# A change to a kernel

A Trainium2 kernel in raw Bass. Each change is traced through the code before it is run; then its result is given, and at the end why.

## The inputs

From the reference program:

~~~python
D_MODEL = 1024
BATCH = 1
SEQ = 1024
DEPTH = 2
DEC_BATCH = 8
DEC_SEQ = 1
PAST_LEN = 8192
PAGE_SIZE = 128
N_EVEN = (DEPTH + 1) // 2
N_ODD = DEPTH // 2
S5_WIDTH = D_MODEL // 2
S5_GROUP = 16
S5_GROUPS = S5_WIDTH // S5_GROUP
S5_STATE = 64
MLA_HEADS = 16
MLA_NOPE = 64
MLA_ROPE = 32
MLA_V = 64
MLA_Q_LORA = 384
MLA_KV_LORA = 256
MLA_THETA = 10000.0
MLA_SCALE = 1.0 / math.sqrt(MLA_NOPE + MLA_ROPE)
SWA_HEADS = 16
SWA_KV_HEADS = 4
SWA_HD = 64
SWA_GQ = SWA_HEADS // SWA_KV_HEADS
WINDOW = 128
ROT_DIM = SWA_HD // 4
ROPE_THETA = 500000.0
SWA_SCALE = 1.0 / math.sqrt(SWA_HD)
D_FF = 2816
CONV_W = 3
EPS = 1e-6
NEG = -1e30
Q_BLOCK = 128
EVEN_IN = S5_WIDTH + MLA_Q_LORA + MLA_KV_LORA + MLA_ROPE
EVEN_MIX = S5_WIDTH + MLA_HEADS * MLA_V
ODD_IN = (SWA_HEADS + 2 * SWA_KV_HEADS) * SWA_HD
ODD_MIX = SWA_HEADS * SWA_HD
kernel_name = 'hybrid_s5_mla_swa_convffn_step'
~~~

The reference program's inputs, by name, type and shape:

~~~text
x_prompt: float32 [1, 1024, 1024]
x_sample: float32 [8, 1, 1024]
page_table: int32 [8, 64]
state_s5_re: float32 [1, 8, 32, 64]
state_s5_im: float32 [1, 8, 32, 64]
cache_mla_ckv: float32 [1, 640, 128, 256]
cache_mla_krope: float32 [1, 640, 128, 32]
cache_swa_k: float32 [1, 8, 128, 4, 64]
cache_swa_v: float32 [1, 8, 128, 4, 64]
state_ffn_conv: float32 [2, 8, 2, 2816]
norm_mix: float32 [2, 1024]
norm_ffn: float32 [2, 1024]
final_norm: float32 [1024]
e_w_in: float32 [1, 1024, 1184]
e_s5_lam_re: float32 [1, 32, 64]
e_s5_lam_im: float32 [1, 32, 64]
e_s5_log_dt: float32 [1, 32]
e_s5_b_re: float32 [1, 32, 64, 16]
e_s5_b_im: float32 [1, 32, 64, 16]
e_s5_c_re: float32 [1, 32, 16, 64]
e_s5_c_im: float32 [1, 32, 16, 64]
e_s5_d: float32 [1, 512]
e_s5_w_glu: float32 [1, 512, 512]
e_s5_b_glu: float32 [1, 512]
e_q_norm: float32 [1, 384]
e_w_uq: float32 [1, 384, 16, 96]
e_kv_norm: float32 [1, 256]
e_w_uk: float32 [1, 256, 16, 64]
e_w_uv: float32 [1, 256, 16, 64]
e_w_out: float32 [1, 1536, 1024]
o_w_in: float32 [1, 1024, 1536]
o_sinks: float32 [1, 16]
o_w_out: float32 [1, 1024, 1024]
f_w_gate: float32 [2, 1024, 2816]
f_w_up: float32 [2, 1024, 2816]
f_conv_w: float32 [2, 3, 2816]
f_conv_b: float32 [2, 2816]
f_w_down: float32 [2, 2816, 1024]
~~~

## The kernel

This version passes the check below. Parts that the changes do not touch are left out, as marked.

~~~python
import math
from contextlib import ExitStack
import numpy as np
import concourse.bass as bass
from concourse import mybir
F32 = mybir.dt.float32
F32R = mybir.dt.float32r
I32 = mybir.dt.int32
ALU = mybir.AluOpType
ACT = mybir.ActivationFunctionType
AX = mybir.AxisListType.X
P = 128
D = 1024
KD = D // P
T = 1024
NS = 8
NT = T + NS
TT = NT // 3
QB = T // P
# ... lines 20 to 29 left out
NOPE, ROPE, DV = 64, 32, 64
# ... lines 31 to 35 left out
MLA_SCALE = 1.0 / float(np.sqrt(NOPE + ROPE))
# ... lines 37 to 40 left out
        self.eng, self.sem, self.n, self.local = eng, sem, start, 0
    def mark(self, ins):
        self.n = self.n + 1
        self.local += 1
        ins.then_inc(self.sem, 1)
    def settle(self):
        self.eng.wait_ge(self.sem, self.n)
    def link(self, ins):
        self.mark(ins)
        self.settle()
# ... lines 51 to 58 left out
        self.nc, self.ones = nc, ones
# ... lines 60 to 85 left out
    def products(self, pe, s, n, kc, x_hi, x_lo, before=()):
# ... lines 87 to 99 left out
def build(nc, A, O):
    with ExitStack() as outer:
        def scope(ctx):
            def sb(name, shape, dt=F32):
                return ctx.enter_context(nc.sbuf_tensor("sb_" + name, shape, dt))
            def ps(name, shape, dt=F32):
                return ctx.enter_context(nc.psum_tensor("ps_" + name, shape, dt))
            return sb, ps
        def sem(name):
            return outer.enter_context(nc.semaphore(name))
        osb, _ = scope(outer)
        const_in = sem("const_in")
        ones = osb("ones", [P, P])
        slabs = Slabs(nc, osb, sem, ones)
        ident = osb("ident", [P, P])
        swap16 = osb("swap16", [P, P])
# ... lines 116 to 125 left out
        dve_chain, act_chain, pool_chain = sem("dve_chain"), sem("act_chain"), sem("pool_chain")
        chain_at = {"dve": 0, "act": 0, "pool": 0}
        V = nc.vector
# ... lines 129 to 133 left out
            def _(sp):
                sp.dma_start(ident[:, :], A["ident"]).then_inc(const_in, 16)
                sp.dma_start(swap16[:, :], A["swap16"]).then_inc(const_in, 16)
                sp.dma_start(gains[:, :], A["gains"]).then_inc(const_in, 16)
                sp.dma_start(gq[:, :], A["gq"]).then_inc(const_in, 16)
                sp.wait_ge(const_in, CONST_LOADS * 16)
            @block.vector
            def _(dve):
                nc.vector.memset(ones[:, :], 1.0)
                nc.vector.memset(eps[:, :], EPS)
                for s in range(2):
                    dve.sem_inc(slabs.split_done[s], 1)
                    dve.sem_inc(slabs.mm_done[s], 1)
                    dve.sem_inc(slabs.free[s], 1)
        v3 = lambda ap: ap.rearrange("p (a b) -> p a b", a=3)
# ... lines 149 to 201 left out
        dtv, mag, mag4, zr, zi, den, am, v1, v2, lr, th, va = (vec[:, q, :] for q in range(12))
# ... lines 203 to 206 left out
        with ExitStack() as ctx:
# ... lines 208 to 224 left out
            with nc.Block() as block:
# ... lines 226 to 242 left out
                def _(pool):
                    with pool.Fori(0, 5) as i:
                        for s in range(2):
                            slabs.split(pool, s, i + n0, KD)
# ... lines 247 to 266 left out
                def _(act):
# ... lines 268 to 287 left out
                    for i, (r, width) in enumerate(((q_r, QL), (kv_r, KVL))):
                        for t in range(3):
                            act.wait_ge(lat_sum, 3 * i + t + 1)
                            nc.scalar.activation(r[:, thirds[t]], tot(t), ACT.Sqrt, scale=1.0 / width,
                                                 bias=eps[:, 0:1]).then_inc(lat_root, 1)
                @block.vector
                def _(dve):
# ... lines 295 to 323 left out
                    def double(j, n0, n1):
# ... lines 325 to 327 left out
                        c0, s0 = tab[:, 0, :, n0:n1], tab[:, 1, :, n0:n1]
# ... lines 329 to 340 left out
                    def scale(i, r, c0, cols, g0):
# ... lines 342 to 382 left out
        zsb, _ = scope(mid)
        mix5 = zsb("mix5", [P, 4, NT])
        with ExitStack() as ctx:
# ... lines 386 to 391 left out
            hh = late("s5_hh", [P, 2, 2, 4, NC5 + 4])
# ... lines 393 to 406 left out
            s_done, s_read, h_done = sem("s5_s_done"), sem("s5_s_read"), sem("s5_h_done")
# ... lines 408 to 410 left out
            with nc.Block() as block:
                @block.sync
                def _(sp):
                    for dst, src in ((bw[:, :, :, :], "s5_b"), (cw[:, :, :, :], "s5_c"),
                                     (dskip[:, :], "s5_d"), (h0[:, :, :, :], "s5_h0")):
                        sp.dma_start(dst, A[src]).then_inc(par_in, 16)
                    sp.wait_ge(hs_done, 1)
                    store(sp, O["s5_s"].rearrange("r p s n -> p r s n"), hs[:, :, :, :])
                    sp.wait_ge(fin_done, 1)
                    store(sp, O["s5_p"].rearrange("r p s -> p r s"), sp_out[:, :, :])
                    sp.wait_ge(out_sem, stores[0])
                @block.tensor
                def _(pe):
                    MM = nc.tensor.matmul
# ... lines 425 to 435 left out
                    for l in range(1, LC):
                        b0 = (0, 6, 4, 6)[l]
# ... lines 438 to 473 left out
                    def local(q):
                        b0 = 4 + 2 * (q % 2)
# ... lines 476 to 484 left out
                    def carried(q):
                        b0 = 4 + 2 * (q % 2)
# ... lines 487 to 514 left out
                def _(act):
# ... lines 516 to 521 left out
                    for l in range(1, LC):
                        b0 = (0, 6, 4, 6)[l]
# ... lines 524 to 526 left out
                    for q in range(4):
                        b0 = 4 + 2 * (q % 2)
# ... lines 529 to 537 left out
                def _(dve):
# ... lines 539 to 560 left out
                    pr, pi = (lambda e: pw[:, 0, e, :]), (lambda e: pw[:, 1, e, :])
# ... lines 562 to 578 left out
                    over = lambda ap, n: ap.unsqueeze(1).broadcast_to((P, n, NTILE5, 32))
# ... lines 580 to 611 left out
                    c0, c1 = over(czw[:, 0], 4), over(czw[:, 1], 4)
# ... lines 613 to 628 left out
                    for q in range(4):
# ... lines 630 to 632 left out
                        dve.wait_ge(s_done, q + 1)
# ... lines 634 to 665 left out
                        V.tensor_copy(last[:, :, 4 * q:4 * q + 4], hh[:, q % 2, :, :, NC5 + 3])
                    b8 = lambda v: v.unsqueeze(2).broadcast_to((P, NTILE5, NS))
                    for r, (zs, zo, a0, a1, op) in enumerate(((zr, zi, ar, ai, ALU.subtract), (zi, zr, ai, ar, ALU.add))):
# ... lines 669 to 674 left out
                        tt(hs[:, r], x8[:, 0], x8[:, 2], ALU.add)
                    ts(nhi[:, :, :], hs[:, 1], -1.0, None, ALU.mult)
                    dve.sem_inc(hs_done, 1)
                    for r, (a0, a1, op) in enumerate(((zr, zi, ALU.subtract), (zi, zr, ALU.add))):
                        V.tensor_tensor(v1, last[:, 0, :], a0, ALU.mult)
                        tt(v2, last[:, 1, :], a1, ALU.mult)
                        tt(sp_out[:, r, :], v1, v2, op)
                    dve.sem_inc(fin_done, 1)
                    chain_at["dve"] = ch.n
        with ExitStack() as ctx:
# ... lines 685 to 687 left out
            w_in, mm_done, gate_done = sem("glu_w_in"), sem("glu_mm_done"), sem("glu_gate_done")
            with nc.Block() as block:
                @block.sync
                def _(sp):
                    sp.dma_start(wg[:, :, :, :], A["s5_wglu"].rearrange("m p k c -> p m k c")).then_inc(w_in, 16)
                    sp.dma_start(bg[:, :], A["s5_bglu"]).then_inc(w_in, 16)
                @block.tensor
                def _(pe):
                    pe.wait_ge(w_in, 32)
                    for m in range(4):
                        if m >= 2:
                            pe.wait_ge(gate_done, m - 1)
                        for t in range(3):
                            for k in range(4):
                                last_mm = nc.tensor.matmul(out[:, m % 2, t, 0:TT], wg[:, m, k, :],
                                                           mix5[:, k, t * TT:(t + 1) * TT], start=k == 0, stop=k == 3)
                        last_mm.then_inc(mm_done, 1)
                @block.scalar
                def _(act):
                    act.wait_ge(w_in, 32)
                    for m in range(4):
                        act.wait_ge(mm_done, m + 1)
                        nc.scalar.activation(gate[:, m, :].rearrange("p (a b) -> p a b", a=3), out[:, m % 2, :, 0:TT],
                                             ACT.Sigmoid, bias=bg[:, m:m + 1]).then_inc(gate_done, 1)
                @block.vector
                def _(dve):
                    dve.wait_ge(mm_done, 4)
                    for m in range(4):
                        dve.wait_ge(gate_done, m + 1)
                        nc.vector.tensor_tensor(mix5[:, m, :], mix5[:, m, :], gate[:, m, :], ALU.mult)
        mixa = zsb("mixa", [P, 8, NT])
        qs = zsb("mla_qs", [NOPE + ROPE, H, NS])
        sel = zsb("dec_sel", [P, H])
        wukT = z[0:NOPE, 0:4, :].rearrange("p a t -> p (a t)")[:, 0:H * KVL].rearrange("p (h c) -> p h c", h=H)
        wuv = slabs.raw.rearrange("p s k m -> p s (k m)")
        dec_w_in, pages_in = sem("dec_w_in"), sem("dec_pages_in")
        rotary = ExitStack()
        outer.enter_context(rotary)
        rot = rotary.enter_context(nc.sbuf_tensor("sb_rot_mla", [P, 2, NT], F32))
        rot_in = sem("rot_in")
        HG, QK = 4, NOPE + ROPE
        with ExitStack() as ctx:
# ... lines 730 to 760 stand in the diff
                    sp.dma_start(mask[:, :, :], A["masks"]).then_inc(mask_in, 16)
                    sp.dma_start(rot[:, :, :], A["rot_mla"]).then_inc(rot_in, 16)
                    with sp.Fori(0, 4) as gi:
# ... lines 764 to 993 stand in the diff
        NCH, CP = 8, 8
        NQ = CP // 4
        SLOTS = 4
        CW = KVL + ROPE
        HP = 32
        with ExitStack() as ctx:
            sb, ps = scope(ctx)
            page_row = sb("dec_page_row", [1, NS * PAGES], I32)
            ql, qr4 = sb("dec_ql", [P, 2, NS, H]), sb("dec_qr4", [P, NS, H])
            qc, qd = sb("dec_qc", [P, 2, HP]), sb("dec_qd", [P, 4, HP])
            cn = sb("dec_cn", [P, 2, NS, H])
            ck = sb("dec_ck", [P, SLOTS, CP, CW])
            kr = sb("dec_kr", [P, 2, CP, ROPE])
            kT = sb("dec_kT", [P, NQ, P])
            cT = sb("dec_cT", [P, NQ, 2, 4, P])
            prob, probT = sb("dec_prob", [P, 2, NQ * P]), sb("dec_probT", [P, 2, NQ * P])
            m_all, l_all, o_all = sb("dec_m", [P, NS]), sb("dec_l", [P, NS]), sb("dec_o", [P, NS, KVL])
            cmax, mnew = sb("dec_cmax", [P, 1]), sb("dec_mnew", [P, 1])
            nbias, drop, decay, rs = (sb("dec_" + n, [P, 2]) for n in ("nbias", "drop", "decay", "rs"))
# ... lines 1013 to 1017 left out
            kr_done, q_ready, mx_done = sem("dec_kr_done"), sem("dec_q_ready"), sem("dec_mx")
            ta_ev, td_ev = sem("dec_ta_ev"), sem("dec_td_ev")
            s_done = sem("dec_s")
            p_done, pt_done, o_ev = sem("dec_p"), sem("dec_pt"), sem("dec_o_ev")
            pt_ev = sem("dec_pt_ev")
            pv_done = sem("dec_pv")
            t_done = sem("dec_t")
            batches = []
            for c in range(NCH):
                batches.append((c, None, 0))
                batches += [(c, q, half) for q in range(NQ) for half in range(2)]
            NB = len(batches)
            assert NB % 4 == 0
            index = batches.index
            V = nc.vector
            def previous(n, c, before):
                return (n, c - 1) if c else None if before is None else (before, NCH - 1)
            with nc.Block() as block:
                @block.sync
                def _(sp):
                    sp.dma_start(page_row[:, :], A["pages"].rearrange("(o n) p -> o (n p)", o=1)).then_inc(pages_in, 16)
                    sp.wait_ge(pages_in, 16)
                    with sp.Fori(0, NS) as n:
                        for c in range(NCH):
                            sp.wait_ge(pv_done, n * NCH + (c + 1))
                            _, numbers = nc.values_load_multi_w_load_instructions(
                                page_row[0:1, bass.ds(n * PAGES + c * CP, CP)], engines=[mybir.EngineType.SP],
                                min_val=0, max_val=POOL_PAGES - 1,
                                skip_runtime_bounds_check_because="page numbers name pages of the pool")
                            for pg, page in enumerate(numbers):
                                sp.dma_start(ck[:, c % SLOTS, pg, :], A["cache"][bass.ds(page, 1)].rearrange("a s c -> s (a c)")
                                             ).then_inc(page_in[(c % SLOTS) * NQ + pg // 4], 16)
                @block.tensor
                def _(pe):
                    MM = nc.tensor.matmul
                    pe.sem_inc(pv_done, 4)
# ... lines 1054 to 1071 left out
                    def turn(n, c, q):
                        if q is None:
                            pe.wait_ge(kr_done, n * NCH + (c + 1))
                        for half in range(1 if q is None else 2):
                            b = index((c, q, half))
                            pe.wait_ge([ta_ev, td_ev][b % 2], n * (NB // 2) + (b // 2 + 1))
# ... lines 1078 to 1081 left out
                            m.then_inc(t_done, 1)
                    def scores(n, c, q):
                        if q == 0:
                            b = index((c, None, 0))
                            pe.wait_ge([ta_ev, td_ev][b % 2], n * (NB // 2) + (b // 2 + 3))
# ... lines 1087 to 1089 left out
                        for half in range(2):
                            b = index((c, q, half))
                            pe.wait_ge([ta_ev, td_ev][b % 2], n * (NB // 2) + (b // 2 + 3))
# ... lines 1093 to 1098 left out
                        m.then_inc(s_done, 1)
# ... lines 1100 to 1105 left out
                    def values(n, c):
                        pe.wait_ge(pt_ev, n * NCH + (c + 2))
                        pe.wait_ge(o_ev, n * NCH + (c + 2))
                        for q in range(NQ):
                            for k in range(4):
                                m = MM(bank[HP * k:HP * (k + 1), 6, 0:KVL], probT[:, c % 2, q * P + HP * k:q * P + HP * (k + 1)],
                                       ck[:, c % SLOTS, 4 * q + k, 0:KVL], start=q == 0, stop=q == NQ - 1)
                        m.then_inc(pv_done, 1)
# ... lines 1114 to 1131 left out
                    nc.tensor.transpose(bank[0:NS, 7, 0:P], m_all[:, :], ident[:, :]).then_inc(pe_i, 1)
                    pe.wait_ge(dve_i, 4)
                    nc.tensor.transpose(bank[:, 5, 0:NS], top.rearrange("p a h -> p (a h)"), ident[0:NS, 0:NS]).then_inc(pe_i, 1)
# ... lines 1135 to 1148 left out
                def _(pool):
                    one = ones[:, 0:ROPE].unsqueeze(1).broadcast_to((P, CP, ROPE))
                    with pool.Fori(0, NS) as n:
                        for c in range(NCH):
                            for quad in range(NQ):
                                pool.wait_ge(page_in[(c % SLOTS) * NQ + quad], n * 128 + (c // SLOTS + 1) * 64)
                            pool.wait_ge(s_done, n * NCH * NQ + (c * NQ + 1))
                            nc.gpsimd.tensor_tensor(kr[:, c % 2], ck[:, c % SLOTS, :, KVL:CW], one, ALU.mult).then_inc(kr_done, 1)
                def read_out(eng, copy, n, parity, c, q, sem_ev):
                    for half in range(1 if q is None else 2):
# ... lines 1159 to 1161 left out
                        eng.wait_ge(t_done, n * NB + (b + 1))
                        eng.wait_ge(s_done, n * NCH * NQ + (c * NQ + (4 if q is None else q + 3)))
                        dst = kT[:, :, :] if q is None else cT[:, q, half, :, :]
                        copy(dst, bank[:, b % 4, 0:(NQ if q is None else 4) * P].rearrange("p (a b) -> p a b", b=P)).then_inc(sem_ev, 1)
                @block.scalar
                def _(act):
                    act.sem_inc(ta_ev, 2)
                    act.sem_inc(p_done, 2)
                    act.sem_inc(pt_ev, 1)
                    def exponential(n, c):
                        act.wait_ge(mx_done, n * NCH + (c + 1))
# ... lines 1173 to 1175 left out
                        nc.scalar.activation(prob[:, c % 2, :], bank[:, 4 + c % 2, 0:NQ * P], ACT.Exp, scale=MLA_SCALE,
                                             bias=nbias[:, k], accum_out=rs[:, k])
                        nc.scalar.activation(decay[:, k], drop[:, k], ACT.Exp, scale=MLA_SCALE).then_inc(p_done, 1)
                    def turned_probs(n, c):
                        act.wait_ge(pt_done, n * NCH + (c + 3))
                        act.wait_ge(pv_done, n * NCH + (c + 3))
# ... lines 1182 to 1201 left out
                def _(dve):
# ... lines 1203 to 1223 left out
                    def queries(n):
                        dve.wait_ge(s_done, n * NCH * NQ + 4)
                        V.tensor_copy(qc[:, :, 0:H], ql[:, :, bass.ds(n, 1), :].rearrange("p c o h -> p c (o h)"))
                        for j in range(4):
                            m = V.tensor_copy(qd[32 * j:32 * j + 32, j:j + 1, 0:H], qr4[32 * j:32 * j + 32, bass.ds(n, 1), :])
                        m.then_inc(q_ready, 1)
                    def maximum(n, c):
# ... lines 1231 to 1238 left out
                    def outputs(n, c):
# ... lines 1240 to 1302 left out
        def ffn_sp(sp, layer, n):
            sp.dma_start(taps[:, :, :], A["f_taps"][layer]).then_inc(ffn_small_in, 16)
            sp.dma_start(past[:, :, :, :], A["f_past"][layer]).then_inc(ffn_small_in, 16)
            c0 = 0
            for gs in GROUPS:
# ... lines 1308 to 1316 left out
                n, c0 = n + gs + KD // 2, c0 + gs
# ... lines 1318 to 1360 left out
        def ffn_dve(dve, ch, layer, n, x, last):
# ... lines 1362 to 1366 left out
            c0 = 0
            for grp, gs in enumerate(GROUPS):
# ... lines 1369 to 1414 left out
                n, c0 = n + KD // 2, c0 + gs
# ... lines 1416 to 1494 left out
                def _(pool):
                    out_pool(pool, 3, n_out)
                    ffn_pool(pool, n_ffn)
                    with pool.Fori(0, 6) as i:
                        for s in range(2):
                            slabs.split(pool, s, i + n_in, KD)
# ... lines 1501 to 1570 left out
        with ExitStack() as ctx:
# ... lines 1572 to 1597 left out
            UN = len(units)
# ... lines 1599 to 1693 left out
                    def turned(i, j):
                        act.wait_ge(t_done, i * 2 * UN + (2 * j + 5))
                        act.wait_ge(pv_done, i * UN + (j + 1))
                        nc.scalar.copy(probT[:, j % 2, 0, :], bank[:, 4, :]).then_inc(ta_ev, 1)
                    def outputs(i, j):
                        s, p, half = units[j]
                        c0 = 4 * p + 2 * half
                        act.wait_ge(pv_done, i * UN + (j + 3))
                        nc.scalar.copy(mix1[:, c0:c0 + 2, bass.ds(i * 2 * P + s * P, P)],
                                       bank[:, 6 + j % 2, 0:2 * P].rearrange("p (a q) -> p a q", a=2)).then_inc(o_ev, 1)
# ... lines 1704 to 1740 left out
                    def normalise(i, j):
                        q = j % 2
                        dve.wait_ge(exp_done, i * UN + (j + 3))
                        ch.link(V.tensor_tensor(den[:, q, :], rs[:, q, :], es[:, q, :], ALU.add))
                        ch.link(V.reciprocal(rinv[:, q, :], den[:, q, :]))
                        for a in range(4):
                            m = V.tensor_scalar(prob[:, q, a, :], prob[:, q, a, :], rinv[:, q, a:a + 1], None, ALU.mult)
                        m.then_inc(prob_done, 1)
                    def turned(i, j):
                        dve.wait_ge(t_done, i * 2 * UN + (2 * j + 6))
                        dve.wait_ge(pv_done, i * UN + (j + 1))
                        V.tensor_copy(probT[:, j % 2, 1, :], bank[:, 5, :]).then_inc(td_ev, 1)
# ... lines 1753 to 1784 left out
                def _(sp):
                    sp.dma_start(vc[:, :, :, :], A["swa_v"]).then_inc(in1, 16)
# ... lines 1787 to 1819 left out
                def _(act):
                    act.wait_ge(dv1, 4)
                    for buf in (s_sb, pn, es1):
                        m = nc.scalar.activation(buf[:, :], buf[:, :], ACT.Exp)
                    m.then_inc(ac1, 1)
# ... lines 1825 to 1892 left out
                def _(pool):
                    out_pool(pool, 2, n_out)
                    ffn_pool(pool, n_ffn)
# ... lines 1896 to 1906 left out
                def _(act):
                    out_parts(act, src1[0], 0, n_out)
                    out_parts(act, src1[1], 1, n_out)
                    out_norm_act(act, 3, n_out + 4, gain_of(3))
                    norm_roots(act, 3, tot, D)
                    ffn_act(act, 1, n_ffn)
                    out_norm_act(act, 4, n_end - 4, None)
                    norm_roots(act, 4, end, D)
# ... lines 1915 to 1942 left out
    half = width // 2
# ... lines 1944 to 2023 left out
    R = {k: np.asarray(r["out_" + k]) for k in outs}
# ... lines 2025 to 2038 left out
~~~

## The check

Each version is built for the chip and then run in the instruction-level simulator with its race detector on. The run must end, and the outputs must be finite and agree with the reference within bounds. A version can fail by a data race, a semaphore race, a deadlock, NaN or inf, wrong values, a read of memory that it has not written, or a refusal by the build. The simulator fills memory that was never written with NaN and refuses most reads of bytes that still belong to an earlier tile. The race detector takes semaphore waits and drains, with what follows from them, as order. Queue order serves between TensorE's matmuls and transposes, except in the row-tile case below; on another engine it does not order a compute instruction's write after an earlier compute instruction's read, whatever the distance. It also counts as data races, when nothing orders them, two engines on one PSUM bank and 32-partition quadrant, reads included; two matmuls from different row tiles of one tiling mode into one bank and quadrant; and two Pool instructions in which different Q7 cores both read or both write the same 16 partitions, the cores being counted from each operand's start partition. A wait on an engine's compute instruction covers its earlier compute instructions. Most reads of SBUF or PSUM bytes last written under another tensor's name are refused, padding included.

## Change 1, to the kernel above

~~~diff
--- before.py
+++ after.py
@@ -730,31 +730,36 @@
             sb, ps = scope(ctx)
             wq, wkv = sb("mla_wq", [P, 3, 3 * P]), sb("mla_wkv", [P, 2, 4 * P])
             qg, kg, vg = sb("mla_q", [QK, HG, NT]), sb("mla_k", [QK, HG, T]), sb("mla_v", [P, QB, HG * DV])
-            qraw, ra, rb = sb("mla_qraw", [P, NT]), sb("mla_ra", [P, NT]), sb("mla_rb", [P, NT])
+            qraw, ra, rb = sb("mla_qraw", [P, NT]), z[:, 0, :], z[:, 1, :]
             mask = sb("mla_mask", [P, 2, P])
-            prob, probT = sb("mla_prob", [P, 2, T]), sb("mla_probT", [P, 2, QB, P])
-            mx, nmx, rs, rinv = (sb("mla_" + n, [P, 4]) for n in ("mx", "nmx", "rs", "rinv"))
-            onat = sb("mla_onat", [P, 2, 2 * DV])
+            prob = [sb("mla_prob_s", [P, 2, 512]), sb("mla_prob_l", [P, 2, T])]
+            probT = [sb("mla_probT_s", [P, 2, 2, 4, P]), sb("mla_probT_l", [P, 2, 2, QB, P])]
+            mx, nmx = sb("mla_mx", [P, 4]), sb("mla_nmx", [P, 4])
+            rs, rinv, diag = sb("mla_rs", [P, 2, 4]), sb("mla_rinv", [P, 4]), sb("mla_diag", [P, 2, 2, P])
+            over = sb("mla_over", [P, 1, P])
             bank = ps("mla_bank", [P, 8, 512])
             w_in, mask_in, proj = sem("mla_w_in"), sem("mla_mask_in"), sem("mla_proj")
             act_ev, dve_ev, qs_done = sem("mla_act_ev"), sem("mla_dve_ev"), sem("mla_qs_done")
             s_done, mx_done, exp_done = sem("mla_s"), sem("mla_mx"), sem("mla_exp")
-            t_done, ta_ev, td_ev = sem("mla_t"), sem("mla_ta_ev"), sem("mla_td_ev")
+            t_done, t_ev, rinv_done, diag_done = sem("mla_t"), sem("mla_t_ev"), sem("mla_rinv"), sem("mla_diag")
             pv_done, o_done = sem("mla_pv"), sem("mla_o")
-            UNITS, NPROJ = 32, 10
-            units = [(hp, qb, hh) for hp in range(2) for qb in (0, 7, 1, 6, 2, 5, 3, 4) for hh in range(2)]
-            batches = []
-            for u in range(UNITS + 2):
-                if u < UNITS:
-                    batches += [(u, b0, min(4, units[u][1] + 1 - b0)) for b0 in range(0, units[u][1] + 1, 4)]
-                if u >= 3 and u % 2 == 1:
-                    batches.append((None, (u - 3) // 2, 1))
-            NB = len(batches)
-            assert NB % 2 == 0
-            of_pair = lambda pr: batches.index((None, pr, 1))
-            of_unit = lambda u: [b for b, (v, _, _) in enumerate(batches) if v == u]
-            v3 = lambda ap: ap.rearrange("p (a b) -> p a b", a=3)
-            v2 = lambda ap: ap.rearrange("p (a b) -> p a b", a=2)
+            UNITS, NPROJ, NB, NPAIR = 32, 9, 48, 16
+            swap_lanes = [q ^ 16 for q in range(32)]
+            def unit(u):
+                qd, big, hh = u // 4, u % 2, u // 2 % 2
+                qb = ((0, 7), (1, 6), (2, 5), (3, 4))[qd % 4][big]
+                return qd, big, hh, qb, 2 * (qd // 4) + hh
+            def batches(u):
+                qd, big, hh, qb, _ = unit(u)
+                b = 6 * qd + 3 * hh + big
+                return [(b + j, 4 * j, min(4, qb + 1 - 4 * j)) for j in range(1 + big)]
+            def score(u):
+                _, big, hh, qb, _ = unit(u)
+                s = bank[:, 2 * hh:2 * hh + 2, :].rearrange("p a b -> p (a b)") if big else bank[:, 4, :]
+                return s[:, 0:(qb + 1) * P]
+            last_of = lambda pr: 4 * (pr // 2) + 2 + pr % 2
+            split3 = lambda ap: ap.rearrange("p (a b) -> p a b", a=3)
+            split2 = lambda ap: ap.rearrange("p (a b) -> p a b", a=2)
             with nc.Block() as block:
                 @block.sync
                 def _(sp):
@@ -764,230 +769,204 @@
                         sp.wait_ge(proj, gi * NPROJ + 1)
                         sp.dma_start(wq[:, :, :], A["w_uq"][bass.ds(gi, 1)].rearrange("a p k c -> p (a k) c")).then_inc(w_in, 16)
                         sp.dma_start(wkv[:, :, :], A["w_ukv"][bass.ds(gi, 1)].rearrange("a p k c -> p (a k) c")).then_inc(w_in, 16)
+                    sp.wait_ge(dve_ev, 4 * 5)
                     sp.dma_start(wukT[:, :, :], A["w_ukT"]).then_inc(dec_w_in, 16)
                     sp.dma_start(wuv[:, :, :], A["w_uv"]).then_inc(dec_w_in, 16)
                     sp.dma_start(sel[:, :], A["sel"]).then_inc(dec_w_in, 16)
+                @block.gpsimd
+                def _(pool):
+                    with pool.Fori(0, 4) as gi:
+                        for pr in range(NPAIR):
+                            big = pr % 2
+                            pool.wait_ge(rinv_done, gi * NPAIR + (pr + 1))
+                            nc.gpsimd.tensor_tensor(diag[:, big], ident[:, :].unsqueeze(1).broadcast_to((P, 2, P)),
+                                                    rinv[:, 2 * big:2 * big + 2].unsqueeze(2).broadcast_to((P, 2, P)),
+                                                    ALU.mult).then_inc(diag_done, 1)
                 @block.tensor
                 def _(pe):
                     pe.sem_inc(proj, 1)
                     MM = nc.tensor.matmul
                     with pe.Fori(0, 4) as gi:
-                        pe.wait_ge(w_in, gi * 32 + 32)
-                        for e in (ta_ev, td_ev):
-                            pe.wait_ge(e, gi * (NB // 2) + 1)
-                        for tile, b0, (s, w) in ((0, 0, (None, 0)), (1, 3, (None, 0)), (2, 0, (act_ev, 1))):
-                            if s is not None:
-                                pe.wait_ge(s, gi * 5 + w)
+                        def queries(tile, b0):
                             for t in range(3):
                                 for k in range(3):
                                     m = MM(bank[:, b0 + t, 0:TT], wq[:, k, tile * P:(tile + 1) * P],
                                            z[:, 4 + k, t * TT:(t + 1) * TT], start=k == 0, stop=k == 2)
                             m.then_inc(proj, 1)
-                        def keys(tile):
+                        def keys(tile, b0):
                             for t in range(2):
                                 for k in range(2):
-                                    m = MM(bank[:, 3 + t, :], wkv[:, k, tile * P:(tile + 1) * P],
+                                    m = MM(bank[:, b0 + t, :], wkv[:, k, tile * P:(tile + 1) * P],
                                            z[:, 7 + k, t * 512:(t + 1) * 512], start=k == 0, stop=k == 1)
                             m.then_inc(proj, 1)
-                        pe.wait_ge(dve_ev, gi * 5 + 1)
-                        keys(0)
+                        pe.wait_ge(w_in, gi * 32 + 32)
+                        pe.wait_ge(exp_done, gi * UNITS + 1)
+                        queries(2, 0)
+                        pe.wait_ge(t_ev, gi * NB + 1)
+                        queries(0, 3)
+                        pe.wait_ge(act_ev, gi * 5 + 1)
+                        queries(1, 0)
+                        pe.wait_ge(o_done, gi * NPAIR + 1)
+                        keys(0, 6)
                         pe.wait_ge(act_ev, gi * 5 + 2)
-                        for t in range(3):
-                            m = MM(bank[:, t, 0:TT], swap16[:, :], qraw[:, t * TT:(t + 1) * TT], start=True, stop=True)
-                        m.then_inc(proj, 1)
-                        pe.wait_ge(dve_ev, gi * 5 + 2)
-                        keys(1)
-                        for v in range(4):
-                            if v == 0:
-                                pe.wait_ge(o_done, gi * UNITS + 1)
-                            elif v == 2:
-                                pe.wait_ge(dve_ev, gi * 5 + 4)
-                            elif v == 3:
-                                pe.wait_ge(act_ev, gi * 5 + 4)
+                        keys(1, 3)
+                        for v, b0 in enumerate((5, 6, 7, 0)):
+                            if v == 1:
+                                pe.wait_ge(dve_ev, gi * 5 + 3)
                             for half in range(2):
                                 tok = slice((2 * v + half) * P, (2 * v + half + 1) * P)
                                 for k in range(2):
-                                    m = MM(bank[:, 6 + v % 2, half * 256:half * 256 + 256], z[:, 7 + k, tok],
+                                    m = MM(bank[:, b0, half * 256:half * 256 + 256], z[:, 7 + k, tok],
                                            wkv[:, k, 2 * P:4 * P], start=k == 0, stop=k == 1)
                             m.then_inc(proj, 1)
-                        pe.wait_ge(act_ev, gi * 5 + 5)
-                        pe.wait_ge(dve_ev, gi * 5 + 5)
                         def scores(u):
-                            hp, qb, hh = units[u]
-                            h, n = 2 * hp + hh, (qb + 1) * P
-                            if u >= 2:
-                                pe.wait_ge(exp_done, gi * UNITS + (u - 1))
-                            for c0 in range(0, n, 512):
-                                c1 = min(n, c0 + 512)
-                                m = MM(bank[:, 2 * (u % 2) + c0 // 512, 0:c1 - c0], qg[:, h, qb * P:(qb + 1) * P],
-                                       kg[:, h, c0:c1], start=True, stop=True)
+                            qd, big, hh, qb, h = unit(u)
+                            if big and u >= 4:
+                                pe.wait_ge(exp_done, gi * UNITS + (u - 2))
+                            elif not big and u >= 2:
+                                pe.wait_ge(exp_done, gi * UNITS + u)
+                            for c0 in range(0, (qb + 1) * P, 512):
+                                c1 = min((qb + 1) * P, c0 + 512)
+                                m = MM(score(u)[:, c0:c1], qg[:, h, qb * P:(qb + 1) * P], kg[:, h, c0:c1], start=True, stop=True)
                             m.then_inc(s_done, 1)
                         def turn(u):
-                            pe.wait_ge(exp_done, gi * UNITS + (u + 1))
-                            for b in of_unit(u):
-                                _, b0, nb = batches[b]
+                            qd, big, hh, qb, h = unit(u)
+                            pe.wait_ge(exp_done, gi * UNITS + (u + 2))
+                            for b, b0, nb in batches(u):
                                 if b >= 2:
-                                    pe.wait_ge([ta_ev, td_ev][b % 2], gi * (NB // 2) + (b // 2 + 1))
+                                    pe.wait_ge(t_ev, gi * NB + b)
                                 for q in range(nb):
-                                    m = nc.tensor.transpose(bank[:, 4 + b % 2, q * P:(q + 1) * P],
-                                                            prob[:, u % 2, (b0 + q) * P:(b0 + q + 1) * P], ident[:, :])
+                                    m = nc.tensor.transpose(bank[:, 5 + b % 2, q * P:(q + 1) * P],
+                                                            prob[big][:, hh, (b0 + q) * P:(b0 + q + 1) * P], ident[:, :])
                                 m.then_inc(t_done, 1)
-                        def values(u):
-                            hp, qb, hh = units[u]
-                            h, pr = 2 * hp + hh, u // 2
-                            for b in of_unit(u):
-                                pe.wait_ge([ta_ev, td_ev][b % 2], gi * (NB // 2) + (b // 2 + 2))
-                            if u >= 2:
-                                pe.wait_ge(o_done, gi * UNITS + u)
+                        def values(pr):
+                            u = last_of(pr)
+                            qd, big, _, qb, h = unit(u)
+                            pe.wait_ge(t_ev, gi * NB + (batches(u)[-1][0] + 2))
+                            pe.wait_ge(o_done, gi * NPAIR + max(pr, 1))
                             for kb in range(qb + 1):
-                                m = MM(bank[:, 6 + u % 2, 0:DV], probT[:, u % 2, kb, :], vg[:, kb, h * DV:(h + 1) * DV],
+                                for hh in range(2):
+                                    MM(bank[hh * DV:(hh + 1) * DV, 7, big * 256:big * 256 + P],
+                                       vg[:, kb, (h - 1 + hh) * DV:(h + hh) * DV], probT[big][:, qd % 2, hh, kb, :],
                                        start=kb == 0, stop=kb == qb)
+                            pe.wait_ge(diag_done, gi * NPAIR + (pr + 1))
+                            for hh in range(2):
+                                m = MM(bank[hh * DV:(hh + 1) * DV, 7, big * 256 + P:big * 256 + 2 * P], ones[:, 0:DV],
+                                       diag[:, big, hh, :], start=True, stop=True)
                             m.then_inc(pv_done, 1)
-                        def turn_out(pr):
-                            pe.wait_ge(o_done, gi * UNITS + (2 * pr + 3))
-                            b = of_pair(pr)
-                            pe.wait_ge([ta_ev, td_ev][b % 2], gi * (NB // 2) + (b // 2 + 1))
-                            nc.tensor.transpose(bank[:, 4 + b % 2, 0:P], onat[:, pr % 2, :],
-                                                ident[:, :]).then_inc(t_done, 1)
+                        pe.wait_ge(act_ev, gi * 5 + 3)
                         scores(0)
-                        for u in range(UNITS + 2):
-                            if u + 1 < UNITS:
-                                scores(u + 1)
-                            if 1 <= u <= UNITS:
-                                values(u - 1)
+                        pe.wait_ge(act_ev, gi * 5 + 5)
+                        scores(1)
+                        pe.wait_ge(dve_ev, gi * 5 + 5)
+                        for u in range(UNITS + 1):
+                            if u + 2 < UNITS:
+                                scores(u + 2)
                             if u < UNITS:
                                 turn(u)
-                            if u >= 3 and u % 2 == 1:
-                                turn_out((u - 3) // 2)
+                            if u >= 3 and u % 4 in (3, 0):
+                                values((u - 3) // 4 * 2 + (u % 4 == 0))
                 @block.scalar
                 def _(act):
-                    act.sem_inc(ta_ev, 1)
+                    act.sem_inc(exp_done, 1)
+                    act.sem_inc(t_ev, 1)
                     with act.Fori(0, 4) as gi:
                         act.wait_ge(proj, gi * NPROJ + 2)
+                        nc.scalar.copy(split3(qraw[:, :]), bank[:, 0:3, 0:TT]).then_inc(act_ev, 1)
+                        act.wait_ge(proj, gi * NPROJ + 3)
                         for hh in range(2):
-                            m = nc.scalar.copy(v3(qg[0:NOPE, hh, :]), bank[hh * NOPE:(hh + 1) * NOPE, 0:3, 0:TT])
+                            m = nc.scalar.copy(split3(qg[0:NOPE, hh, :]), bank[hh * NOPE:(hh + 1) * NOPE, 3:6, 0:TT])
                         m.then_inc(act_ev, 1)
-                        act.wait_ge(proj, gi * NPROJ + 4)
-                        nc.scalar.copy(v3(qraw[:, :]), bank[:, 0:3, 0:TT]).then_inc(act_ev, 1)
-                        act.wait_ge(proj, gi * NPROJ + 7)
+                        act.wait_ge(proj, gi * NPROJ + 6)
                         for hh in range(2):
-                            m = nc.scalar.copy(v2(kg[0:NOPE, 2 + hh, :]), bank[hh * NOPE:(hh + 1) * NOPE, 3:5, :])
+                            m = nc.scalar.copy(split2(kg[0:NOPE, 2 + hh, :]), bank[hh * NOPE:(hh + 1) * NOPE, 3:5, :])
                         m.then_inc(act_ev, 1)
-                        for v in (1, 3):
-                            act.wait_ge(proj, gi * NPROJ + (8 + v))
-                            nc.scalar.copy(vg[:, 2 * v:2 * v + 2, :], v2(bank[:, 7, :])).then_inc(act_ev, 1)
+                        for v, b0 in ((1, 6), (3, 0)):
+                            act.wait_ge(proj, gi * NPROJ + (7 + v))
+                            nc.scalar.copy(vg[:, 2 * v:2 * v + 2, :], split2(bank[:, b0, :])).then_inc(act_ev, 1)
                         def exponential(u):
-                            hp, qb, hh = units[u]
+                            qd, big, hh, qb, _ = unit(u)
                             act.wait_ge(mx_done, gi * UNITS + (u + 1))
-                            if u >= 2:
-                                act.wait_ge(t_done, gi * NB + (of_unit(u - 2)[-1] + 1))
-                            nc.scalar.activation(prob[:, u % 2, 0:(qb + 1) * P],
-                                                 bank[:, 2 * (u % 2):2 * (u % 2) + 2, :].rearrange("p a b -> p (a b)")[:, 0:(qb + 1) * P],
-                                                 ACT.Exp, scale=MLA_SCALE, bias=nmx[:, u % 4:u % 4 + 1],
-                                                 accum_out=rs[:, u % 4:u % 4 + 1]).then_inc(exp_done, 1)
+                            if u >= 4:
+                                act.wait_ge(t_done, gi * NB + (batches(u - 4)[-1][0] + 1))
+                            nc.scalar.activation(prob[big][:, hh, 0:(qb + 1) * P], score(u), ACT.Exp, scale=MLA_SCALE,
+                                                 bias=nmx[:, u % 4:u % 4 + 1],
+                                                 accum_out=rs[:, qd % 2, 2 * big + hh:2 * big + hh + 1]).then_inc(exp_done, 1)
                         def turned(u):
-                            for b in of_unit(u):
-                                if b % 2 == 0:
-                                    _, b0, nb = batches[b]
-                                    act.wait_ge(t_done, gi * NB + (b + 1))
-                                    if u >= 2:
-                                        act.wait_ge(pv_done, gi * UNITS + (u - 1))
-                                    nc.scalar.copy(probT[:, u % 2, b0:b0 + nb, :],
-                                                   bank[:, 4, 0:nb * P].rearrange("p (a b) -> p a b", b=P)).then_inc(ta_ev, 1)
-                        def outputs(pr):
-                            (hp, qb, _), b = units[2 * pr], of_pair(pr)
-                            if b % 2 == 0:
+                            qd, big, hh, qb, _ = unit(u)
+                            if qd >= 2:
+                                act.wait_ge(pv_done, gi * NPAIR + (2 * (qd - 2) + big + 1))
+                            for b, b0, nb in batches(u):
                                 act.wait_ge(t_done, gi * NB + (b + 1))
-                                nc.scalar.copy(mixa[:, bass.ds(gi * 2 + hp, 1), qb * P:(qb + 1) * P],
-                                               bank[:, 4:5, 0:P]).then_inc(ta_ev, 1)
+                                nc.scalar.copy(probT[big][:, qd % 2, hh, b0:b0 + nb, :],
+                                               bank[:, 5 + b % 2, 0:nb * P].rearrange("p (a b) -> p a b", b=P)).then_inc(t_ev, 1)
                         exponential(0)
-                        for u in range(UNITS + 2):
+                        for u in range(UNITS):
                             if u + 1 < UNITS:
                                 exponential(u + 1)
-                            if u < UNITS:
-                                turned(u)
-                            if u >= 3 and u % 2 == 1:
-                                outputs((u - 3) // 2)
+                            turned(u)
                 @block.vector
                 def _(dve):
                     ch = Chain(dve, dve_chain, chain_at["dve"])
-                    V = nc.vector
                     dve.sem_inc(o_done, 1)
-                    dve.sem_inc(td_ev, 1)
                     V.tensor_copy(kg[NOPE:QK, :, :], z[0:ROPE, 9, 0:T].unsqueeze(1).broadcast_to((ROPE, HG, T)))
                     dve.wait_ge(mask_in, 16)
                     dve.wait_ge(rot_in, 16)
                     n0 = ch.n
-                    PER = 1 + 3 * UNITS
+                    PER = 2 + 2 * UNITS + NPAIR
                     with dve.Fori(0, 4) as gi:
                         ch.n, ch.local = n0 + gi * PER, 0
-                        dve.wait_ge(proj, gi * NPROJ + 3)
-                        for hh in range(2):
-                            m = V.tensor_copy(v3(qg[0:NOPE, 2 + hh, :]), bank[hh * NOPE:(hh + 1) * NOPE, 3:6, 0:TT])
-                        m.then_inc(dve_ev, 1)
-                        dve.wait_ge(proj, gi * NPROJ + 5)
-                        for hh in range(2):
-                            m = V.tensor_copy(v2(kg[0:NOPE, hh, :]), bank[hh * NOPE:(hh + 1) * NOPE, 3:5, :])
-                        m.then_inc(dve_ev, 1)
-                        dve.wait_ge(act_ev, gi * 5 + 2)
-                        V.tensor_tensor(ra[:, :], qraw[:, :], rot[:, 0, :], ALU.mult)
-                        dve.wait_ge(proj, gi * NPROJ + 6)
-                        ch.link(V.tensor_tensor(v3(rb[:, :]), bank[:, 0:3, 0:TT], v3(rot[:, 1, :]), ALU.mult))
+                        dve.wait_ge(act_ev, gi * 5 + 1)
+                        ch.mark(V.stream_shuffle(rb, qraw[:, :], swap_lanes))
+                        V.tensor_tensor(ra, qraw[:, :], rot[:, 0, :], ALU.mult)
+                        ch.settle()
+                        ch.link(V.tensor_tensor(rb, rb, rot[:, 1, :], ALU.mult))
                         for h in range(HG):
                             r0 = slice(32 * h, 32 * h + 32)
                             m = V.tensor_tensor(qg[NOPE:QK, h, :], ra[r0, :], rb[r0, :], ALU.add)
                         m.then_inc(dve_ev, 1)
-                        for v in (0, 2):
-                            dve.wait_ge(proj, gi * NPROJ + (8 + v))
-                            V.tensor_copy(vg[:, 2 * v:2 * v + 2, :], v2(bank[:, 6, :])).then_inc(dve_ev, 1)
-                        dve.wait_ge(act_ev, gi * 5 + 1)
+                        dve.wait_ge(proj, gi * NPROJ + 4)
+                        for hh in range(2):
+                            m = V.tensor_copy(split3(qg[0:NOPE, 2 + hh, :]), bank[hh * NOPE:(hh + 1) * NOPE, 0:3, 0:TT])
+                        m.then_inc(dve_ev, 1)
+                        dve.wait_ge(proj, gi * NPROJ + 5)
+                        for hh in range(2):
+                            m = V.tensor_copy(split2(kg[0:NOPE, hh, :]), bank[hh * NOPE:(hh + 1) * NOPE, 6:8, :])
+                        m.then_inc(dve_ev, 1)
+                        for v, b0 in ((0, 5), (2, 7)):
+                            dve.wait_ge(proj, gi * NPROJ + (7 + v))
+                            V.tensor_copy(vg[:, 2 * v:2 * v + 2, :], split2(bank[:, b0, :])).then_inc(dve_ev, 1)
+                        def maximum(u):
+                            qd, big, hh, qb, _ = unit(u)
+                            s, c = score(u), slice(u % 4, u % 4 + 1)
+                            block_ = s[:, qb * P:(qb + 1) * P]
+                            dve.wait_ge(s_done, gi * UNITS + (u + 1))
+                            ch.link(V.tensor_tensor(block_, block_, mask[:, 1, :], ALU.add))
+                            ch.link(V.tensor_reduce(mx[:, c], s, AX, ALU.max))
+                            V.tensor_scalar(nmx[:, c], mx[:, c], -MLA_SCALE, None, ALU.mult).then_inc(mx_done, 1)
+                        def inverse(pr):
+                            big = pr % 2
+                            dve.wait_ge(exp_done, gi * UNITS + (last_of(pr) + 2))
+                            V.reciprocal(rinv[:, 2 * big:2 * big + 2],
+                                         rs[:, pr // 2 % 2, 2 * big:2 * big + 2]).then_inc(rinv_done, 1)
+                        def outputs(pr):
+                            qd, big, _, qb, _ = unit(last_of(pr))
+                            dve.wait_ge(pv_done, gi * NPAIR + (pr + 1))
+                            ch.link(V.tensor_copy(over[:, 0, :], bank[:, 7, big * 256 + P:big * 256 + 2 * P]))
+                            V.tensor_tensor(mixa[:, bass.ds(gi * 2 + qd // 4, 1), qb * P:(qb + 1) * P],
+                                            bank[:, 7:8, big * 256:big * 256 + P], over[:, :, :], ALU.mult).then_inc(o_done, 1)
+                        maximum(0)
+                        dve.wait_ge(act_ev, gi * 5 + 2)
                         dve.wait_ge(dve_ev, gi * 5 + 5)
                         V.tensor_copy(qs[:, bass.ds(gi * HG, HG), :], qg[:, :, T:NT]).then_inc(qs_done, 1)
-                        def maximum(u):
-                            hp, qb, hh = units[u]
-                            s = bank[:, 2 * (u % 2):2 * (u % 2) + 2, :].rearrange("p a b -> p (a b)")
-                            diag = s[:, qb * P:(qb + 1) * P]
-                            c = slice(u % 4, u % 4 + 1)
-                            dve.wait_ge(s_done, gi * UNITS + (u + 1))
-                            ch.link(V.tensor_tensor(diag, diag, mask[:, 1, :], ALU.add))
-                            ch.link(V.tensor_reduce(mx[:, c], s[:, 0:(qb + 1) * P], AX, ALU.max))
-                            V.tensor_scalar(nmx[:, c], mx[:, c], -MLA_SCALE, None, ALU.mult).then_inc(mx_done, 1)
-                        def normalise(u):
-                            hp, qb, hh = units[u]
-                            pr, c = u // 2, slice(u % 4, u % 4 + 1)
-                            dve.wait_ge(exp_done, gi * UNITS + (u + 1))
-                            ch.link(V.reciprocal(rinv[:, c], rs[:, c]))
-                            dve.wait_ge(pv_done, gi * UNITS + (u + 1))
-                            if pr >= 2:
-                                dve.wait_ge(t_done, gi * NB + (of_pair(pr - 2) + 1))
-                            V.tensor_scalar(onat[:, pr % 2, hh * DV:(hh + 1) * DV],
-                                            bank[:, 6 + u % 2, 0:DV],
-                                            rinv[:, c], None, ALU.mult).then_inc(o_done, 1)
-                        def turned(u):
-                            for b in of_unit(u):
-                                if b % 2 == 1:
-                                    _, b0, nb = batches[b]
-                                    dve.wait_ge(t_done, gi * NB + (b + 1))
-                                    if u >= 2:
-                                        dve.wait_ge(pv_done, gi * UNITS + (u - 1))
-                                    V.tensor_copy(probT[:, u % 2, b0:b0 + nb, :],
-                                                  bank[:, 5, 0:nb * P].rearrange("p (a b) -> p a b", b=P)).then_inc(td_ev, 1)
-                        def outputs(pr):
-                            (hp, qb, _), b = units[2 * pr], of_pair(pr)
-                            if b % 2 == 1:
-                                dve.wait_ge(t_done, gi * NB + (b + 1))
-                                V.tensor_copy(mixa[:, bass.ds(gi * 2 + hp, 1), qb * P:(qb + 1) * P],
-                                              bank[:, 5:6, 0:P]).then_inc(td_ev, 1)
-                        maximum(0)
+                        maximum(1)
                         for u in range(UNITS + 2):
-                            if u + 1 < UNITS:
-                                maximum(u + 1)
-                            if 1 <= u <= UNITS:
-                                normalise(u - 1)
-                            if u < UNITS:
-                                turned(u)
-                            if u >= 3 and u % 2 == 1:
-                                outputs((u - 3) // 2)
+                            if u + 2 < UNITS:
+                                maximum(u + 2)
+                            if u < UNITS and u % 4 >= 2:
+                                inverse(u // 4 * 2 + u % 4 - 2)
+                            if u >= 4 and u % 4 in (0, 1):
+                                outputs((u - 4) // 4 * 2 + u % 4)
                         assert ch.local == PER, ch.local
                     chain_at["dve"] = n0 + 4 * PER
         rotary.close()
~~~

### Trace

1. Hunks in order.
 - Allocation: `ra`, `rb` become `z[:, 0, :]`, `z[:, 1, :]`. `prob` and `probT` split into small and large tensors. `rs`, `rinv`, `diag` and `over` are reshaped or new. Semaphores `t_ev`, `rinv_done`, `diag_done` replace `ta_ev`, `td_ev`.
 - Helpers: `unit`, `batches`, `score`, `last_of`. NPROJ goes from 10 to 9, NB is 48, NPAIR is 16.
 - Sync: `wait_ge(dve_ev, 4 * 5)` before the `wukT` load.
 - Pool: new block that builds `diag` from `ident` and `rinv`.
 - TensorE: projections over banks 0-7, scores in banks 0-3 (large) and 4 (small), turns in 5 and 6, all outputs in bank 7, now transposed, with a ones-times-diag matmul for the scale.
 - ScalarE: all turn copies. VectorE: shuffle rope, maxima, reciprocals, output multiply.

2. Space. New per-partition bytes: `prob` 4096 + 8192, `probT` 8192 + 16384, `diag` 2048, `over` 512. Gone: `ra`/`rb` 8256, `onat` 1024, old `prob` and `probT` 16384. Net growth is about 13.8 KB. The resident total depends on omitted lines (the slab buffers and whatever else is held), so it cannot be formed; this stays an unknown.

3. `ra`/`rb` in `z`. Could they meet the `wukT` load, which writes `z[0:NOPE, 0:4, :]`? VectorE raises `dve_ev` five times per trip: rope, q copy, k copy, two v copies. Twenty means the last rope read has finished, and SP waits for 20. Both views carry the name of `z`, and `rb` is written by the shuffle before it is read. Slots 0-3 of `z` were already given up to `wukT` in this block.

4. Rope. `ch.mark` on the shuffle, then `ra`, then `ch.settle()`, then a linked multiply on `rb`, then the adds. `ra` is issued between the mark and the linked multiply; the link waits on an instruction after it, so `ra` is covered as well. `swap_lanes` is q^16, the half-rotation that `swap16` names; its contents are not printed.

5. Projection phase, gi = 0. `proj` starts at 1.
 - queries(2, 0) gives 2, queries(0, 3) gives 3. After `act_ev` 1 banks 0-2 are free, and queries(1, 0) gives 4.
 - keys(0, 6) gives 5 on banks 6-7. `act_ev` 2 frees 3-5, and keys(1, 3) gives 6.
 - v=0 uses bank 5 (7). v=1 waits `dve_ev` 3, which covers VectorE's read of banks 0-2 and 6-7; then banks 6, 7, 0 give 8, 9, 10.
 That is nine increments, matching NPROJ. SP at gi=1 waits 10, after the last weight read.

6. Entry to scores. scores(0) uses bank 4, read under `act_ev` 3, which is waited. scores(1) uses banks 0-1; `act_ev` 5 covers v=3's bank 0. `dve_ev` 5 covers banks 5 and 7. These handoffs hold.

7. Chain count. Per trip: one mark, one link for `rb`, two links per maximum (64), one per output (16). Sum 82 = `2 + 2 * UNITS + NPAIR`. The assertion holds.

8. Batches. Unit 0: batch 0. Unit 1: b = 1, giving 1 and 2. Unit 2: 3. Unit 3: 4, 5. Unit 4: 6. The last unit, 31 (qd 7, hh 1, big): 46, 47. All 48 are in order, banks alternate 5 and 6, and turn waits `t_ev` gi*48+b, meaning batch b-2 has been copied.

9. `diag`/`rinv`. inverse(0) runs in VectorE trip 2 after `exp_done` 4 (units 0-2). Pool builds `diag[:, 0]`. inverse(2) in trip 6 overwrites `rinv[0:2]`; outputs(0) in trip 4 waited `pv_done` 1, which follows `diag_done` 1. So the reuse is ordered. Pool touches only SBUF.

10. Accumulation in bank 7. Each half writes 64 partitions, two quadrants, so the two hh groups clear separate bits. The diag matmuls with start=True follow the end of the values group. The Trainium skill's PSUM page says a first matmul clears bits over the bank and written quadrants without clearing data, so finished sums from the other `big` survive.

11. Now the cross-engine use of bank 7. Both parities live there: `bank[..., 7, big * 256 : ...]`. values(pr) waits `o_done` gi*16 + max(pr, 1). `o_done` starts at 1, so after outputs(0) it is 2. values(1) asks for only 1, which is the initial increment. The wait protects the column half used two pairs earlier, not the neighbouring half. Is outputs(0) ordered before values(1) some other way?

12. Trace at gi = 0.
 - TensorE trip 3 issues values(0), raising `pv_done` to 1. Trip 4 issues scores(6), turn(4), values(1).
 - scores(6) waits `exp_done` 6 (units 0-4), from maximum(4) in VectorE trip 2. turn(4) waits `exp_done` 6 and `t_ev` 6.
 - values(1): last_of(1) = 3, its last batch is 5, so `t_ev` 7. ScalarE's turned(3) supplies this after exponential(4), with no `pv_done` wait since qd = 0.
 - Its diag matmuls wait `diag_done` 2, from inverse(1) in VectorE trip 3.
 - VectorE trip 4 issues maximum(6), which needs scores(6), and only then outputs(0), which waits `pv_done` 1 and reads bank 7 columns 128-255, then 0-127.
 Every wait in front of values(1) is met by VectorE work from trip 3 or earlier. Nothing makes it follow outputs(0), and outputs(0) does not wait for `pv_done` 2.

13. So TensorE writes bank 7, columns 256-511, on all four quadrants while VectorE reads columns 0-255 of the same bank and quadrants. The columns are disjoint, but the same PSUM page states that a collision goes by bank and quadrant, not address. The check counts it as a data race. A middle pair behaves alike: values(5) waits `o_done` 5, which is outputs(3), leaving outputs(4) free to overlap. The last, values(15), waits 15, which is outputs(13), leaving outputs(14).

14. Remaining places. Between trips, keys(0, 6) waits `o_done` (gi+1)*16+1, all sixteen outputs. The queue orders turned over TensorE, ScalarE and VectorE show no cycle: scores(u+2) needs exponentials that need maxima from earlier trips. No deadlock is seen.

15. Ranking: the unordered bank 7 pair, values(1) against outputs(0), exists on every schedule and is met in the first gi trip. The unformed space total is the only rival, since a refusal would come earlier, but no printed line shows it. The forecast is a data race through a PSUM bank conflict.

Verdict before the run: it fails with a data race (chance of passing: 6 in 100).

### Result

The version failed with a data race.

~~~text
PsumBankConflict: PSUM bank conflict (core 0): DVE READ(ps_mla_bank) and the earlier PE WRITE(ps_mla_bank) both use PSUM bank 7, partitions 0-31, and nothing orders them: the earlier instruction is PE instruction #1289 and engine DVE is only synchronized with PE instructions through #1272.
Prior Instruction I-2407 :  PE Matmult out=[dt.float32@ps_mla_bank_set+3840:[[4096, 64], [1, 128]]] in=[dt.float32@sb_mla_probT_l_set+896:[[4096, 128], [1, 128]], dt.float32@sb_mla_v_set+1792:[[2048, 128], [1, 64]]] start_tensor_calc=False stop_tensor_calc=True tile_size=(128, 64) tile_position=(0, 0) 
Current Instruction I-3627 : DVE TensorCopy wait:S[mla_pv]>=R[DVE_tmp_3624] out=[dt.float32@sb_mla_over_set:[[128, 128], [1, 128]]] in=[dt.float32@ps_mla_bank_set+3712:[[4096, 128], [1, 128]]]  update:S[dve_chain]++1
~~~

## Trying a fix

Steps 11 to 13 hold: PE I-2407, columns 256 on, is values(1); DVE I-3627, columns 128 to 255, is outputs(0). DVE covers PE through #1272, not #1289. values(pr) must wait for outputs(pr - 1), count pr + 1.

~~~diff
--- before.py
+++ after.py
@@ -844,5 +844,5 @@
                             qd, big, _, qb, h = unit(u)
                             pe.wait_ge(t_ev, gi * NB + (batches(u)[-1][0] + 2))
-                            pe.wait_ge(o_done, gi * NPAIR + max(pr, 1))
+                            pe.wait_ge(o_done, gi * NPAIR + (pr + 1))
                             for kb in range(qb + 1):
                                 for hh in range(2):
~~~

With one initial increment, count pr + 1 means outputs(pr - 1) has read bank 7. No cycle appears: values(1) stands in TensorE trip 4 after scores(6), all that outputs(0) behind maximum(6) needs; later pairs behave alike. The wait also orders outputs(14)'s read of over before outputs(15) rewrites it. Space and chain count stay unchanged. The remaining risk is a hidden fault in the new rope or in code not printed. Chance of passing: 87 in 100.

The patched version passed the check.

The pass confirms that `pr + 1` closes the bank 7 race and that no deadlock follows, in the simulator; the patched version was not run on a chip. It cures the fault with no more order than the shared bank needs. It gives up the overlap of `values(pr)` with `outputs(pr - 1)` and keeps the rest of the change. The printed code shows no other place to mend.

## Why change 1 failed

The rule, in the check and on the Trainium skill's PSUM page, goes by bank and quadrant, not columns. The original kernel used `6 + u % 2`, a bank per parity, so its wait for the unit two back was enough.

A chip can meet this fault: that page says colliding accesses raise an error and can return wrong data. Whether these two would overlap in time on a chip was not measured.

The trace in hindsight. Steps 11 to 13 decided it. Recounted: the 82 chain entries, nine projections, 48 batches and the thresholds 5 and 15 hold. One slip: step 1 lists `rinv` among the tensors reshaped or new, but it stays `[P, 4]`; nothing rests on it.

Step 15 is also wrong to call the space total the only rival. `over` has one slot, and between `outputs(14)` and `outputs(15)` VectorE issues no `maximum`, whose links would cover the earlier read. `values(15)` waited only for `outputs(13)`, so the copy that rewrites `over` in `outputs(15)` was not ordered after the read in `outputs(14)`. The check counts that as a race too. The run stopped at the bank conflict first, and the same patch orders this pair.

Step 2's space total rested on omitted allocations; the version built, which settles it. Step 4 left the contents of `swap16` unprinted; the pass shows the values of the shuffle rope within bounds. Step 14's finding of no deadlock was not tested by the failing run; the patched version, with a stricter wait, ran to the end.

To carry over. When a change moves alternating PSUM outputs from two banks into column halves of one, recheck each reuse wait: where the halves share quadrants, it must also cover another engine's reads of the neighbouring half, because conflicts go by bank and quadrant.
